# A change to a kernel

A Trainium2 kernel in Tile. Each change is traced through the code before it is run; then its result is given, and at the end why.

## The inputs

From the reference program:

~~~python
D_MODEL = 1024
BATCH = 1
SEQ = 512
DEPTH = 2
CHUNK = 64
MEM_LEN = 256
POOL_GROUPS = 4
POOL_WINDOWS = (2, 4, 8, 16)
POOL_WIDTH = D_MODEL // 2
POOL_GC = POOL_WIDTH // POOL_GROUPS
N_HEADS = 8
HEAD_DIM = 64
ATTN_WIDTH = N_HEADS * HEAD_DIM
IDX_HEADS = 8
IDX_DIM = 64
TOPK_MAX = 256
Q_BLOCK = 128
ATTN_SCALE = HEAD_DIM ** -0.5
IDX_W_SCALE = (IDX_DIM ** -0.5) * (IDX_HEADS ** -0.5)
MEM_HEADS = 4
MEM_HEAD_DIM = 128
MEM_WIDTH = MEM_HEADS * MEM_HEAD_DIM
MEM_SCALE = MEM_HEAD_DIM ** -0.5
N_BRANCH = 3
REL_BUCKETS = 32
REL_MAX_DIST = 1024
EPS = 1e-6
NEG = -1e30
IN_SPLITS = (POOL_WIDTH, POOL_WIDTH,
             ATTN_WIDTH, ATTN_WIDTH, ATTN_WIDTH, ATTN_WIDTH,
             IDX_HEADS * IDX_DIM, IDX_DIM, IDX_HEADS,
             MEM_WIDTH, MEM_WIDTH,
             N_BRANCH * D_MODEL)
IN_COLS = sum(IN_SPLITS)
kernel_name = "hybrid_pool_dsa_mem_gated_trunk"
_drawn_inputs = setup_inputs
def setup_inputs(seed: int = 0) -> dict:
    key = jax.random.key(seed)
    ks = jax.random.split(key, 14)
    f32 = jnp.float32
    nrm = lambda k, shape, scale: jax.random.normal(k, shape, f32) * scale
    return {
        "x": nrm(ks[0], (BATCH, SEQ, D_MODEL), 1.0),
        "mem": nrm(ks[1], (BATCH, MEM_LEN, D_MODEL), 1.0),
        "norm_g": 1.0 + nrm(ks[2], (DEPTH, D_MODEL), 0.02),
        "w_in": nrm(ks[3], (DEPTH, D_MODEL, IN_COLS), D_MODEL ** -0.5),
        "pool_w": nrm(ks[4], (DEPTH, POOL_GROUPS, POOL_GC, POOL_GC), POOL_GC ** -0.5),
        "pool_scale": 1.0 + nrm(ks[5], (DEPTH, POOL_WIDTH), 0.02),
        "mem_norm_g": 1.0 + nrm(ks[6], (DEPTH, D_MODEL), 0.02),
        "w_mem_kv": nrm(ks[7], (DEPTH, D_MODEL, 2 * MEM_WIDTH), D_MODEL ** -0.5),
        "w_branch": nrm(ks[8], (DEPTH, N_BRANCH, POOL_WIDTH, D_MODEL), POOL_WIDTH ** -0.5),
        "w_out": nrm(ks[9], (DEPTH, D_MODEL, D_MODEL), D_MODEL ** -0.5),
        "rel_bias": nrm(ks[10], (REL_BUCKETS, N_HEADS), 0.5),
        "final_g": 1.0 + nrm(ks[11], (D_MODEL,), 0.02),
    }
def setup_inputs(seed=0):
    import zlib
    import numpy as np
    out = dict(_drawn_inputs(seed))
    spreads = {}
    factors = {'norm_g': 3.569, 'pool_scale': 6.372, 'mem_norm_g': 8.0, 'final_g': 2.829}
    for name, (base, spread) in spreads.items():
        noise = np.random.default_rng([zlib.crc32(name.encode()), seed]).standard_normal(out[name].shape)
        drawn = base * np.exp(spread * noise) if base else spread * noise
        out[name] = __import__('jax').numpy.asarray(drawn.astype(out[name].dtype))
    for name, factor in factors.items():
        out[name] = (out[name] * factor).astype(out[name].dtype)
    return out
~~~

## The kernel

This version passes the check below.

~~~python
from contextlib import ExitStack
import numpy as np
import concourse.bass as bass
import concourse.tile as tile
from concourse import mybir
from concourse.masks import make_identity
from concourse._compat import with_exitstack
F32 = mybir.dt.float32
F32R = mybir.dt.float32r
AF = mybir.ActivationFunctionType
ALU = mybir.AluOpType
AX = mybir.AxisListType
PSUM = bass.MemoryType.PSUM
DRAM = bass.MemoryType.DRAM
P = 128
D = 1024
S = 512
M = 256
DEPTH = 2
KT = D // P
H = 8
DH = 64
MH = 4
TOPK = 128
NQ = S // P
EPS = 1e-6
NEG = -1e30
TAKEN = -3e38
ATTN_SCALE = 64 ** -0.5
IDX_W_SCALE = (64 ** -0.5) * (8 ** -0.5)
MEM_SCALE = 128 ** -0.5
NREL = 640
C_PU, C_PZ, C_AQ, C_AK, C_AV, C_AZ = 0, 512, 1024, 1536, 2048, 2560
C_IQ, C_IK, C_MQ, C_MZ, C_G = 3072, 3584, 3656, 4168, 4680
TILED = (("iq", C_IQ, 4), ("mq", C_MQ, 4), ("pu", C_PU, 4), ("aq", C_AQ, 4), ("ak", C_AK, 4),
         ("mz", C_MZ, 4), ("pz", C_PZ, 4), ("az", C_AZ, 4), ("g0", C_G, 8), ("g1", C_G + 1024, 8),
         ("g2", C_G + 2048, 8))
TILE_AT = {}
_n = 0
for _name, _c, _k in TILED:
    TILE_AT[_name] = _n
    _n += _k
N_TILED = _n
G_NORM, G_MEM, G_POOL, G_FINAL = 0, 8, 16, 40
@with_exitstack
def kernel_body(
    ctx: ExitStack,
    tc: tile.TileContext,
    xT: bass.AP,
    memT: bass.AP,
    small: bass.AP,
    w_tiled: bass.AP,
    w_idx: bass.AP,
    w_av: bass.AP,
    w_pool: bass.AP,
    w_mk: bass.AP,
    w_mv: bass.AP,
    w_br: bass.AP,
    w_out: bass.AP,
    rel_bias: bass.AP,
    onehot: bass.AP,
    out: bass.AP,
):
    nc = tc.nc
    V, A, G, T = nc.vector, nc.scalar, nc.gpsimd, nc.tensor
    cpool = ctx.enter_context(tc.tile_pool(name="cpool", bufs=1))
    keep = ctx.enter_context(tc.tile_pool(name="keep", bufs=1))
    wpool = ctx.enter_context(tc.tile_pool(name="wpool", bufs=3))
    work = ctx.enter_context(tc.tile_pool(name="work", bufs=2))
    dram = ctx.enter_context(tc.tile_pool(name="dram", bufs=1, space=DRAM))
    psum = ctx.enter_context(tc.tile_pool(name="psum", bufs=1, space=PSUM))
    count = [0]
    on_pe, on_pool, on_act, on_dve, on_sp = [], [], [], [], []
    def matmul(*a, **kw):
        on_pe[:] = [T.matmul(*a, **kw)]
    def behind_pe():
        return tc.issue_after(on_pe[0].ins)
    def nm(base):
        count[0] += 1
        return f"{base}_{count[0]}"
    N_S2 = 56
    SH1, PUMP1, PUMP2 = 0, 2, 9
    IQ_AT = (2, 3)
    MS = (2, 4, 5)
    def s2(base, dt=F32, shape=(P, S)):
        return work.tile(list(shape), dt, tag="s2", name=nm(base), bufs=N_S2)
    def wide(base):
        return work.tile([P, 1280], F32, tag="wide", name=nm(base), bufs=3)
    def small_tile(base, shape, dt=F32, bufs=6):
        return work.tile(list(shape), dt, tag=base, name=nm(base), bufs=bufs)
    PSUM_BUFS = {"pj": 3, "at": 2, "tr": 2, "pv": 1}
    def bank(tag, shape=(P, S)):
        return psum.tile(list(shape), F32, tag=tag, name=nm(tag), bufs=PSUM_BUFS[tag])
    def pj():
        return bank("pj")
    ident = cpool.tile([P, P], F32, tag="ident", name="ident")
    make_identity(nc, ident)
    ones = cpool.tile([P, 1], F32, tag="ones", name="ones")
    G.memset(ones, 1.0)
    mhalf = cpool.tile([P, 4], F32, tag="mhalf", name="mhalf")
    G.memset(mhalf, -0.5)
    warm = cpool.tile([P, 4], F32, tag="warm", name="warm")
    mask0 = cpool.tile([P, P], F32, tag="mask0", name="mask0")
    G.memset(mask0, 0.0)
    G.memset(mask0[0:64, 64:128], NEG)
    gains = cpool.tile([P, 48], F32, tag="gains", name="gains")
    edge = cpool.tile([P, 4, 16], F32, tag="edge", name="edge")
    for g in range(4):
        w = 2 << g
        for t in range(16):
            G.memset(edge[:, g, t:t + 1], float(np.float32(w) / np.float32(min(t + 1, w))))
    h_hi = [keep.tile([P, S], F32R, tag=f"hh{k}", name=f"hh{k}") for k in range(KT)]
    h_lo = [keep.tile([P, S], F32R, tag=f"hl{k}", name=f"hl{k}") for k in range(KT)]
    mem_row = cpool.tile([P, M], F32, tag="mem_row", name="mem_row")
    mem_col = cpool.tile([P, 4], F32, tag="mem_col", name="mem_col")
    pool_share = [0, 0]
    def sub_lo(out_lo, src, hi):
        pool_share[0] += pool_share[1]
        eng = V
        if pool_share[0] >= 4:
            pool_share[0] -= 4
            eng = G
        eng.tensor_sub(out_lo, src, hi)
    def split(hi, lo, src):
        A.copy(hi, src)
        return V.tensor_sub(lo, src, hi)
    def split_scaled(hi, lo, src, scale):
        on_act[:] = [A.mul(hi, src, scale)]
        return V.scalar_tensor_tensor(lo, src, scale, hi.bitcast(F32), op0=ALU.mult, op1=ALU.subtract)
    def chunk(src, n=1024, eng=None):
        raw = wpool.tile([P, 1024], F32, tag="wraw", name=nm("wraw"), bufs=3)
        nc.sync.dma_start(raw[:, :n], src)
        hi = wpool.tile([P, 1024], F32R, tag="whi", name=nm("whi"), bufs=3)
        lo = wpool.tile([P, 1024], F32R, tag="wlo", name=nm("wlo"), bufs=3)
        A.copy(hi[:, :n], raw[:, :n])
        if eng is None:
            sub_lo(lo[:, :n], raw[:, :n], hi[:, :n])
        else:
            eng.tensor_sub(lo[:, :n], raw[:, :n], hi[:, :n])
        return hi, lo
    def mm3(ps, w_hi, w_lo, r_hi, r_lo, start, stop):
        matmul(ps, w_hi, r_hi, start=start, stop=False)
        matmul(ps, w_hi, r_lo, start=False, stop=False)
        matmul(ps, w_lo, r_hi, start=False, stop=stop)
    def mm3v(ps, t_hi, t_lo, w_hi, w_lo, start, stop):
        matmul(ps, t_hi, w_hi, start=start, stop=False)
        matmul(ps, t_hi, w_lo, start=False, stop=False)
        matmul(ps, t_lo, w_hi, start=False, stop=stop)
    def project(c, r_hi, r_lo, nk=KT, off=0, m=P, c0=0, n=S, out=None):
        hi, lo = c
        ps = pj() if out is None else out
        for k in range(nk):
            a = slice(off + k * m, off + k * m + m)
            mm3(ps[:m, :n], hi[:, a], lo[:, a], r_hi[k][:, c0:c0 + n], r_lo[k][:, c0:c0 + n],
                k == 0, k == nk - 1)
        return ps
    def tiled(l, name, i, c0=0, n=S, out=None):
        return project(chunk(w_tiled[l, TILE_AT[name] + i]), h_hi, h_lo, c0=c0, n=n, out=out)
    def square_sums(col, sq, nb, start, stop):
        for b in range(nb):
            matmul(col[:, b:b + 1], sq[:, b * P:(b + 1) * P], ones, start=start and b == 0, stop=stop,
                     skip_group_check=True)
    def rstd_cols(col, nb, r):
        v = small_tile("rs_v", [P, 4])
        V.tensor_scalar(v[:, :nb], col[:, :nb], 1.0 / D, EPS, op0=ALU.mult, op1=ALU.add)
        on_pool[:] = [G.tensor_tensor(r[:, :nb], v[:, :nb], mhalf[:, :nb], op=ALU.pow)]
    def spread(r, nb):
        pb = bank("at")
        for b in range(nb):
            matmul(pb[:, b * P:(b + 1) * P], r[:, b:b + 1].to_broadcast([P, P]), ident,
                     start=True, stop=True)
        return pb
    def norm_add(sums, k, xk, n=S, apart=KT - 1):
        sq = s2("sq")[:, :n]
        on_act[:] = [A.activation(sq, xk, AF.Square)]
        last = on_act[0]
        if k not in (0, apart):
            last = V.tensor_add(sums[0], sums[0], sq)
        else:
            sums.append(sq)
        return last
    def norm_cols(sums, nb=NQ):
        col = bank("tr")
        for i, sq in enumerate(sums):
            square_sums(col, sq, nb, i == 0, i == len(sums) - 1)
        r = small_tile("rs_r", [P, 4])
        rstd_cols(col, nb, r)
        return r
    def norm_x(l, x, pb):
        for k in range(KT):
            hf = s2("hf")
            g = 20 * l + G_NORM + k
            V.scalar_tensor_tensor(hf, x[k], gains[:, g:g + 1], pb, op0=ALU.mult, op1=ALU.mult)
            A.copy(h_hi[k], hf)
            V.tensor_sub(h_lo[k], hf, h_hi[k])
    def load_mem(ks=range(0, KT, 2)):
        ms = []
        for k in ks:
            t = s2("mem", shape=(P, 2, M))
            on_sp[:] = [nc.sync.dma_start(t, memT[k * P:(k + 2) * P, :].rearrange("(a p) m -> p a m", p=P))]
            ms.append(t)
        return ms
    def mem_parts(l, m, k):
        hi = s2("memh", F32R, (P, 2, M))
        lo = s2("meml", F32R, (P, 2, M))
        for a in range(2):
            g = 20 * l + G_MEM + k + a
            on_dve[:] = [split_scaled(hi[:, a, :], lo[:, a, :], m[:, a, :], gains[:, g:g + 1])]
        return [hi[:, 0, :], hi[:, 1, :]], [lo[:, 0, :], lo[:, 1, :]]
    def mem_k(l, h, mh, ml, c, banks):
        if h % 2 == 0:
            banks.append(pj())
        project(c, mh, ml, n=M, out=banks[-1][:, h % 2 * M:h % 2 * M + M])
    def mem_k_norm(banks):
        fs = []
        for ps in banks:
            fs.append(s2("mkf", shape=(P, 2, M)))
            V.tensor_mul(fs[-1], ps.rearrange("p (a m) -> p a m", a=2),
                         mem_row[:, None, :].to_broadcast([P, 2, M]))
        return fs
    def mem_k_end(fs):
        mk = []
        for f in fs:
            hi = s2("mkh", F32R, (P, 2, M))
            lo = s2("mkl", F32R, (P, 2, M))
            split(hi, lo, f)
            mk += [(hi[:, 0, :], lo[:, 0, :]), (hi[:, 1, :], lo[:, 1, :])]
        return mk
    def mem_v(l, c, b, mh, ml, part, pv):
        hi, lo = part
        for a in range(2):
            k = 2 * c + a
            w = slice(a * 512, a * 512 + 512)
            tk = slice(b * P, b * P + P)
            mm3v(pv[b], mh[k][:, tk], ml[k][:, tk], hi[:, w], lo[:, w], k == 0, k == KT - 1)
    def mem_v_end(pv):
        mv = []
        for b in range(2):
            hi = s2("mvh", F32R)
            lo = s2("mvl", F32R)
            split_scaled(hi, lo, pv[b], mem_col[:, b:b + 1])
            mv.append((hi, lo))
        return mv
    nc.scalar.dma_start(gains, small)
    A.activation(warm, mhalf, AF.Square)
    raw, hi, lo = (wpool.tile([P, 1024], t, tag=g, name=nm(g), bufs=3)
                   for t, g in ((F32, "wraw"), (F32R, "whi"), (F32R, "wlo")))
    mem0, mh, ml = [], [], []
    for i in range(2):
        c = slice(i * 512, (i + 1) * 512)
        mem0 += load_mem((4 * i,))
        nc.sync.dma_start(raw[:, c], w_mk[0, 0, :, c])
        mem0 += load_mem((4 * i + 2,))
        for k in (4 * i, 4 * i + 2):
            a, b = mem_parts(0, mem0[k // 2], k)
            mh += a
            ml += b
            if k == 4 * i:
                A.copy(hi[:, c], raw[:, c])
                V.tensor_sub(lo[:, c], raw[:, c], hi[:, c])
    first = [(hi, lo)]
    with tc.issue_after(on_sp[0].ins), tc.issue_after(on_act[0].ins), tc.issue_after(on_dve[0].ins):
        first += [chunk(w_mk[0, 1], eng=V)]
    sq = []
    for k in range(0, KT, 2):
        sq.append(s2("sq", shape=(P, 2, M)))
        G.tensor_mul(sq[-1], mem0[k // 2], mem0[k // 2])
        if k > 0:
            G.tensor_add(sq[0], sq[0], sq[-1])
    x = [s2("x") for _ in range(KT)]
    def load_x(*ks):
        for k in ks:
            last = nc.sync.dma_start(x[k], xT[k * P:(k + 1) * P, :])
        return tc.issue_after(last.ins)
    sums = []
    with load_x(0, 1):
        first.append(chunk(w_mk[0, 2], eng=V))
        behind = load_x(2, 3, 4)
    for k in range(3):
        norm_add(sums, k, x[k])
    with behind, tc.issue_after(on_act[0].ins):
        first.append(chunk(w_mk[0, 3], eng=V))
        behind = load_x(5, 6, 7)
    for k in range(3, 7):
        last = norm_add(sums, k, x[k])
    norm_add(sums, 7, x[7])
    banks, pv = [], [pj(), bank("pv")]
    mem_k(0, 0, mh, ml, first[0], banks)
    for h in (1, 2):
        with behind_pe():
            mem_k(0, h, mh, ml, first[h], banks)
    with behind_pe():
        col = bank("tr")
        for a in range(2):
            square_sums(col, sq[0][:, a, :], 2, a == 0, a == 1)
    with behind, tc.issue_after(last.ins), tc.issue_after(on_act[0].ins):
        rstd_cols(col, 2, mem_col)
        parts_v = [chunk(w_mv[0, c], eng=V) for c in range(2)]
    with behind_pe():
        mem_k(0, 3, mh, ml, first[3], banks)
    with behind_pe():
        r = norm_cols(sums)
    with behind_pe():
        mem_v(0, 0, 0, mh, ml, parts_v[0], pv)
    with behind_pe():
        pb = spread(r, NQ)
    with behind_pe():
        V.tensor_copy(mem_row, spread(mem_col, 2)[:, :M])
    with behind_pe():
        mem_v(0, 0, 1, mh, ml, parts_v[0], pv)
    mkf = mem_k_norm(banks)
    with tc.issue_after(on_pool[0].ins):
        parts_v += [chunk(w_mv[0, c], eng=G) for c in (2, 3)]
    with behind_pe():
        for c in range(1, 4):
            for b in range(2):
                mem_v(0, c, b, mh, ml, parts_v[c], pv)
    norm_x(0, x, pb)
    mk = mem_k_end(mkf)
    mv = mem_v_end(pv)
    bias_one = dram.tile([H, NREL], F32, name="bias_one")
    bias_row = dram.tile([H, P, NREL], F32, name="bias_row")
    x1 = dram.tile([D, S], F32, name="x1")
    def bias_heads():
        oh = wide("oh")[:32, :NREL]
        br = wide("br")[:H, :NREL]
        rb = small_tile("rb", [32, H], bufs=1)
        nc.sync.dma_start(oh, onehot)
        nc.sync.dma_start(rb, rel_bias)
        for i in range(2):
            c = slice(i * 320, (i + 1) * 320)
            ps = bank("at")
            matmul(ps[:H, :320], rb, oh[:, c], start=True, stop=True)
            A.copy(br[:, c], ps[:H, :320])
        nc.sync.dma_start(bias_one, br)
    def bias_rows():
        for h in range(H):
            nc.sync.dma_start(bias_row[h], bass.AP(tensor=bias_one.tensor, offset=bias_one.offset + h * NREL,
                                                   ap=[[0, P], [1, NREL]]))
    def rel_tile(h):
        e = s2("rel")
        nc.sync.dma_start(e, bass.AP(tensor=bias_row.tensor, offset=bias_row.offset + h * P * NREL + 127,
                                     ap=[[NREL - 1, P], [1, 512]]))
        return e
    background = []
    def pump(n, behind):
        n = min(n, len(background))
        if n:
            with tc.issue_after(behind.ins):
                for _ in range(n):
                    background.pop(0)()
    for l in range(DEPTH):
        pool_share[1] = 1
        ps = project(chunk(w_idx[l], 8 * 72, eng=G), h_hi, h_lo, m=72)
        ik_hi = s2("ikh", F32R)
        ik_lo = s2("ikl", F32R)
        for o in (0, 64):
            A.copy(ik_hi[o:o + 64, :], ps[0:64, :])
            V.tensor_sub(ik_lo[o:o + 64, :], ps[0:64, :], ik_hi[0:64, :])
        iw_row = s2("iwr")
        A.mul(iw_row[0:8, :], ps[64:72, :], IDX_W_SCALE)
        iw = small_tile("iw", [P, 3, 8], bufs=2)
        pt = bank("tr")
        for b in range(3):
            T.transpose(pt[:, b * 8:b * 8 + 8], iw_row[0:8, (b + 1) * P:(b + 2) * P], ident[0:8, 0:8])
        V.tensor_copy(iw.rearrange("p a b -> p (a b)"), pt[:, :24])
        def stack_pair(ps, n, scale=None):
            out2 = []
            for e in range(2):
                t = s2("stk", F32R)
                a, b = slice(64 * e, 64 * e + 64), slice(64 - 64 * e, 128 - 64 * e)
                if scale is None:
                    A.copy(t[a, :n], ps[a, :n])
                    V.tensor_sub(t[b, :n], ps[a, :n], t[a, :n])
                else:
                    A.mul(t[a, :n], ps[a, :n], scale)
                    V.scalar_tensor_tensor(t[b, :n], ps[a, :n], scale, t[a, :n].bitcast(F32),
                                           op0=ALU.mult, op1=ALU.subtract)
                out2.append(t)
            return out2
        iq = []
        for i in range(4):
            iq += stack_pair(tiled(l, "iq", i, c0=P, n=S - P, out=bank("at") if i in IQ_AT else None), S - P)
        vt = []
        pv = [pj(), pj(), pj(), bank("pv")]
        def values(c, i, part):
            hi, lo = part
            b, a = divmod(i, 2)
            k = 2 * c + a
            w = slice(a * 512, a * 512 + 512)
            tk = slice(b * P, b * P + P)
            mm3v(pv[b], h_hi[k][:, tk], h_lo[k][:, tk], hi[:, w], lo[:, w], k == 0, k == KT - 1)
        score = {}
        def index_score(qb, h):
            n = (qb + 1) * P
            if h == 0:
                score[qb] = s2("acc")
            acc = score[qb][:, :n]
            ps = bank("at")
            q = iq[h][:, (qb - 1) * P:qb * P]
            matmul(ps[:, :n], q, ik_hi[:, :n], start=True, stop=False)
            matmul(ps[:, :n], q, ik_lo[:, :n], start=False, stop=True)
            r = s2("relu")
            A.activation(r[:, :n], ps[:, :n], AF.Relu)
            w = iw[:, qb - 1, h:h + 1]
            if h == 0:
                V.tensor_scalar(acc, r[:, :n], w, None, op0=ALU.mult)
            else:
                V.scalar_tensor_tensor(acc, r[:, :n], w, acc, op0=ALU.mult, op1=ALU.add)
            if h == 7:
                G.memset(acc[0:64, n - 64:n], NEG)
        part = chunk(w_av[l, 0])
        for i in range(8):
            values(0, i, part)
        if l == 0:
            bias_heads()
        for qb in range(1, NQ):
            part = chunk(w_av[l, qb])
            for h in range(8):
                index_score(qb, h)
                values(qb, h, part)
        for b in range(NQ):
            t2 = []
            for g in range(2):
                t = s2("v", F32R, (P, 4, P))
                src = pv[b][:, g * 256:(g + 1) * 256].rearrange("p (h d) -> p h d", d=DH)
                A.copy(t[:, :, 0:64], src)
                V.tensor_sub(t[:, :, 64:128], src, t[:, :, 0:64])
                t2.append(t)
            vt.append(t2)
        def topk_round(qb, r):
            n = (qb + 1) * P
            a = score[qb]
            m8 = small_tile("m8", [P, 8])
            V.max(m8, a[:, :n])
            V.match_replace(out=a[:, :n], in_to_replace=m8, in_values=a[:, :n], imm_value=TAKEN)
        def mask_of(qb):
            n = (qb + 1) * P
            a = score[qb]
            V.tensor_scalar(a[:, :n], a[:, :n], TAKEN, NEG, op0=ALU.not_equal, op1=ALU.mult)
            G.memset(a[0:64, n - 64:n], NEG)
        for r in range(TOPK // 8):
            for qb in (1, 2, 3):
                background.append(lambda qb=qb, r=r: topk_round(qb, r))
        for qb in (1, 2, 3):
            background.append(lambda qb=qb: mask_of(qb))
        def to_keys(col_of, kb, qbs, col0, hi, lo):
            pt = bank("tr")
            for i, qb in enumerate(qbs):
                T.transpose(pt[:, i * P:(i + 1) * P], col_of(qb, kb), ident)
            n = len(qbs) * P
            A.copy(hi[:, col0:col0 + n], pt[:, :n])
            V.tensor_sub(lo[:, col0:col0 + n], pt[:, :n], hi[:, col0:col0 + n])
        def parts(base):
            return (work.tile([P, 1408], F32R, tag="pth", name=nm(base + "h"), bufs=2),
                    work.tile([P, 1408], F32R, tag="ptl", name=nm(base + "l"), bufs=2))
        y, yh, yl = {}, {}, {}
        mqs, pms, mps = {}, {}, {}
        def mq_tile(h):
            hi = s2("mqh", F32R)
            lo = s2("mql", F32R)
            mqs[h] = hi, lo
            return split(hi, lo, tiled(l, "mq", h, out=bank("at") if h == 0 else None))
        def mem_soft(h):
            mq_hi, mq_lo = mqs.pop(h)
            st = small_tile("mst", [P, 4, 4], bufs=4)
            pms[h] = []
            for g in range(2):
                ps = bank("at")
                for a in range(2):
                    tk = slice((2 * g + a) * P, (2 * g + a + 1) * P)
                    o = ps[:, a * M:(a + 1) * M]
                    matmul(o, mq_hi[:, tk], mk[h][0], start=True, stop=False)
                    matmul(o, mq_hi[:, tk], mk[h][1], start=False, stop=False)
                    matmul(o, mq_lo[:, tk], mk[h][0], start=False, stop=True)
                V.tensor_reduce(st[:, 0, 2 * g:2 * g + 2], ps.rearrange("p (a m) -> p a m", a=2),
                                op=ALU.max, axis=AX.X)
                V.tensor_scalar(st[:, 1, 2 * g:2 * g + 2], st[:, 0, 2 * g:2 * g + 2], -MEM_SCALE, None,
                                op0=ALU.mult)
                pp = s2("pm")
                for a in range(2):
                    i = 2 * g + a
                    A.activation(pp[:, a * M:(a + 1) * M], ps[:, a * M:(a + 1) * M], AF.Exp,
                                 bias=st[:, 1, i:i + 1], scale=MEM_SCALE, accum_out=st[:, 2, i:i + 1])
                V.reciprocal(st[:, 3, 2 * g:2 * g + 2], st[:, 2, 2 * g:2 * g + 2])
                for a in range(2):
                    i = 2 * g + a
                    V.tensor_scalar(pp[:, a * M:(a + 1) * M], pp[:, a * M:(a + 1) * M],
                                    st[:, 3, i:i + 1], None, op0=ALU.mult)
                    pms[h].append(pp[:, a * M:(a + 1) * M])
        def mem_turn(h):
            pm = pms.pop(h)
            hi, lo = parts("pm")
            for mb in range(2):
                to_keys(lambda qb, kb: pm[qb][:, kb * P:(kb + 1) * P], mb, range(NQ), mb * S, hi, lo)
            mps[h] = hi, lo
        def mem_mix(h):
            hi, lo = mps.pop(h)
            ps = bank("pv")
            for mb in range(2):
                w = slice(h * P, h * P + P)
                c = slice(mb * S, mb * S + S)
                mm3(ps, mv[mb][0][:, w], mv[mb][1][:, w], hi[:, c], lo[:, c], mb == 0, mb == 1)
            t = s2("ym")
            A.copy(t, ps)
            y["m", h] = t
        pw = s2("pw", shape=(P, 4, P))
        nc.sync.dma_start(pw, w_pool[l].rearrange("p (g d) -> p g d", g=4))
        pw_hi = s2("pwh", F32R, (P, 4, P))
        pw_lo = s2("pwl", F32R, (P, 4, P))
        A.copy(pw_hi, pw)
        G.tensor_sub(pw_lo, pw, pw_hi)
        pools, pls = {}, {}
        def pool_tile(g):
            ps = tiled(l, "pu", g)
            u = wide("pu")
            G.memset(u[:, 0:16], 0.0)
            A.copy(u[:, 16:16 + S], ps)
            uw = s2("uw")
            A.mul(uw, ps, float(2 << g))
            cur = u
            step = 1
            for i in range(g + 1):
                nxt = wide("ps")
                if i < g:
                    G.memset(nxt[:, 0:16], 0.0)
                G.tensor_add(nxt[:, 16:16 + S], cur[:, 16:16 + S], cur[:, 16 - step:16 + S - step])
                cur = nxt
                step *= 2
            G.tensor_mul(cur[:, 16:32], cur[:, 16:32], edge[:, g, :])
            d = s2("pd")
            G.tensor_sub(d, cur[:, 16:16 + S], uw)
            pools[g] = d
        def pool_split(g):
            hi = s2("plh", F32R)
            lo = s2("pll", F32R)
            pls[g] = hi, lo
            split_scaled(hi, lo, pools.pop(g), 1.0 / (2 << g))
        def pool_mix(g):
            hi, lo = pls.pop(g)
            ps = bank("pv")
            mm3(ps, pw_hi[:, g, :], pw_lo[:, g, :], hi, lo, True, True)
            t = s2("yp")
            A.mul(t, ps, gains[:, 20 * l + G_POOL + g:20 * l + G_POOL + g + 1])
            y["p", g] = t
        def z_tile(b, i):
            ps = tiled(l, b + "z", i)
            t = s2("z")
            A.activation(t, ps, AF.Tanh, scale=0.5)
            V.scalar_tensor_tensor(t, t, 1.0, ps, op0=ALU.add, op1=ALU.mult)
            V.tensor_mul(t, t, y.pop((b, i)))
            yh[b, i] = s2("yh", F32R)
            yl[b, i] = s2("yl", F32R)
            return split_scaled(yh[b, i], yl[b, i], t, 0.5)
        acc, gate = {}, {}
        mg_hi, mg_lo = {}, {}
        def gate_tile(bi, j):
            ps = tiled(l, f"g{bi}", j)
            s = s2("sg")
            A.activation(s, ps, AF.Tanh, scale=0.5)
            gate[bi, j] = s
        def branch_tile(bi, jp):
            b = "pam"[bi]
            c = chunk(w_br[l, bi, jp])
            for a in range(2):
                j = 2 * jp + a
                s = gate.pop((bi, j))
                ps = project(c, [yh[b, i] for i in range(4)], [yl[b, i] for i in range(4)], nk=4, off=a * 512)
                last = V.scalar_tensor_tensor(s, s, 1.0, ps, op0=ALU.add, op1=ALU.mult)
                if j not in acc:
                    acc[j] = s
                else:
                    G.tensor_add(acc[j], acc[j], s)
            return last
        def merge(j):
            mg_hi[j] = s2("mgh", F32R)
            mg_lo[j] = s2("mgl", F32R)
            split_scaled(mg_hi[j], mg_lo[j], acc[j], 0.5)
        def branch_units(bi):
            out = []
            for jp in range(4):
                out += [lambda j=2 * jp + a: gate_tile(bi, j) for a in range(2)]
                out.append(lambda jp=jp: branch_tile(bi, jp))
            return out
        qs, khs, kls = {}, {}, {}
        def q_pair(i):
            qs[2 * i], qs[2 * i + 1] = stack_pair(tiled(l, "aq", i), S, ATTN_SCALE)
        def k_pair(i):
            ps = tiled(l, "ak", i)
            for e in range(2):
                kh = s2("kh", F32R)
                kl = s2("kl", F32R)
                a, b = slice(64 * e, 64 * e + 64), slice(64 - 64 * e, 128 - 64 * e)
                A.copy(kh[a, :], ps[a, :])
                A.copy(kh[b, :], ps[a, :])
                V.tensor_sub(kl[a, :], ps[a, :], kh[a, :])
                V.tensor_sub(kl[b, :], ps[a, :], kh[a, :])
                khs[2 * i + e], kls[2 * i + e] = kh, kl
        probs, pts = {}, {}
        Q_COL = (0, 128, 384, 768)
        def bias_of(h):
            rel = rel_tile(h)
            p = wide("p")
            for qb in range(NQ):
                n = (qb + 1) * P
                mb = mask0 if qb == 0 else score[qb]
                G.tensor_add(p[:, Q_COL[qb]:Q_COL[qb] + n], rel[:, 512 - n:512], mb[:, :n])
            probs[h] = p
        def soft(h, qbs):
            p = probs[h]
            st = small_tile("ast", [P, 3, 4], bufs=6)
            for qb in qbs:
                n = (qb + 1) * P
                nn = max(n, 256)
                ps = bank("at")
                q = qs[h][:, qb * P:(qb + 1) * P]
                matmul(ps[:, :nn], q, khs[h][:, :nn], start=True, stop=False)
                matmul(ps[:, :nn], q, kls[h][:, :nn], start=False, stop=True)
                pq = p[:, Q_COL[qb]:Q_COL[qb] + n]
                V.tensor_tensor_reduce(out=pq, in0=ps[:, :n], in1=pq, op0=ALU.add, op1=ALU.min,
                                       scale=-1.0, scalar=3e38, accum_out=st[:, 0, qb:qb + 1])
                A.activation(pq, pq, AF.Exp, bias=st[:, 0, qb:qb + 1], scale=-1.0,
                             accum_out=st[:, 1, qb:qb + 1])
                V.reciprocal(st[:, 2, qb:qb + 1], st[:, 1, qb:qb + 1])
                V.tensor_scalar(pq, pq, st[:, 2, qb:qb + 1], None, op0=ALU.mult)
        KEY_COL = (0, 512, 896, 1152)
        def turn(h, kbs):
            p = probs[h]
            if h not in pts:
                pts[h] = parts("pt")
                for t in pts[h]:
                    G.memset(t[:, 1152:1280].bitcast(F32), 0.0)
            hi, lo = pts[h]
            def col_of(qb, kb):
                c = Q_COL[qb] + kb * P
                return p[:, c:c + P]
            for kb in kbs:
                to_keys(col_of, kb, range(kb, NQ), (0, 512, 896, 1280)[kb], hi, lo)
        def mix(h):
            hi, lo = pts.pop(h)
            ps = bank("pv")
            e = h % 2
            for kb in range(NQ):
                q0 = min(kb, 2) * P
                w = vt[kb][h // 4][:, h % 4, :]
                for part in (hi, lo):
                    matmul(ps[:, q0:S], w, part[:, KEY_COL[kb]:KEY_COL[kb] + S - q0],
                             start=kb == 0 and part is hi, stop=kb == NQ - 1 and part is lo)
            if e == 0:
                y["a", h // 2] = s2("ya")
            t = s2("yt")
            a, b = slice(64 * e, 64 * e + 64), slice(64 - 64 * e, 128 - 64 * e)
            A.copy(t[a, :], ps[b, :])
            V.tensor_add(y["a", h // 2][a, :], ps[a, :], t[a, :])
        pool_share[1] = SH1
        units, after = [], {}
        for i in range(4):
            units += [lambda i=i: mq_tile(i), lambda i=i: pool_tile(3 - i)]
            for n, f in ((MS[0], lambda i=i: mem_soft(i)), (MS[1], lambda i=i: mem_turn(i)), (MS[2], lambda i=i: mem_mix(i)),
                         (4, lambda i=i: pool_split(3 - i)), (6, lambda i=i: pool_mix(3 - i))):
                after.setdefault(2 * i + n, []).append(f)
        units += [lambda b=b, i=i: z_tile(b, 3 - i if b == "p" else i) for b in "mp" for i in range(4)]
        for n, u in enumerate(units):
            for f in after.get(n, ()):
                f()
            last = u()
            if last:
                pump(PUMP1, last)
        if l == 0:
            bias_rows()
        for f in branch_units(0):
            last = f()
            if last:
                pump(PUMP2, last)
        q_pair(0)
        k_pair(0)
        while background:
            background.pop(0)()
        bias_of(0)
        pool_share[1] = 0
        fill = branch_units(2)
        def filler(i, pair):
            if i % 2 == 0 and i < 6:
                pair(i // 2 + 1)
            elif fill:
                fill.pop(0)()
        for i in range(H + 1):
            if i < H:
                soft(i, (0, 1))
                if i + 1 < H:
                    bias_of(i + 1)
            filler(i, q_pair)
            if i < H:
                soft(i, (2, 3))
            if i > 1:
                mix(i - 2)
            if i > 0:
                turn(i - 1, (0, 1))
            filler(i, k_pair)
            if i > 0:
                turn(i - 1, (2, 3))
        filler(H + 1, None)
        mix(H - 1)
        while fill:
            fill.pop(0)()
        for i in range(4):
            z_tile("a", i)
        if l + 1 < DEPTH:
            mh, ml = [], []
            for i, m in enumerate(load_mem()):
                a, b = mem_parts(l + 1, m, 2 * i)
                mh += a
                ml += b
        for jp in range(4):
            for a in range(2):
                gate_tile(1, 2 * jp + a)
            branch_tile(1, jp)
            for a in range(2):
                merge(2 * jp + a)
        x = []
        sums, first = [], []
        src = xT if l == 0 else x1
        for j in range(KT):
            x.append(s2("x"))
            nc.sync.dma_start(x[j], src[j * P:(j + 1) * P, :])
        mg = [mg_hi[k] for k in range(KT)], [mg_lo[k] for k in range(KT)]
        if l + 1 < DEPTH:
            for j in range(KT):
                ps = project(chunk(w_out[l, j]), *mg)
                V.tensor_add(x[j], x[j], ps)
                nc.scalar.dma_start(x1[j * P:(j + 1) * P, :], x[j])
                norm_add(sums, j, x[j], apart=None)
            banks = []
            mem_k(l + 1, 0, mh, ml, chunk(w_mk[l + 1, 0], eng=G), banks)
            c1, c2 = (chunk(w_mk[l + 1, h], eng=G) for h in (1, 2))
            with behind_pe():
                r = norm_cols(sums)
            with behind_pe():
                mem_k(l + 1, 1, mh, ml, c1, banks)
            with behind_pe():
                pb = spread(r, NQ)
            norm_x(l + 1, x, pb)
            mem_k(l + 1, 2, mh, ml, c2, banks)
            mem_k(l + 1, 3, mh, ml, chunk(w_mk[l + 1, 3], eng=G), banks)
            mk = mem_k_end(mem_k_norm(banks))
            pv = [pj(), bank("pv")]
            for c in range(4):
                part = chunk(w_mv[l + 1, c], eng=G)
                for b in range(2):
                    mem_v(l + 1, c, b, mh, ml, part, pv)
            mv = mem_v_end(pv)
    sums = {0: [], 1: []}
    def last_tile(j, c, halves):
        c0, n = halves[0] * 256, len(halves) * 256
        ps = project(c, *mg, c0=c0, n=n)
        xj = x[j][:, c0:c0 + n]
        V.tensor_add(xj, xj, ps[:, :n])
        for i in halves:
            norm_add(sums[i], counts[i], x[j][:, i * 256:i * 256 + 256], 256)
            counts[i] += 1
        A.mul(xj, xj, gains[:, G_FINAL + j:G_FINAL + j + 1])
    def finish(half, r):
        c = slice(half * 256, half * 256 + 256)
        pb = spread(r, 2)
        if half == 0:
            pbs = s2("pbs")
            A.copy(pbs[:, :256], pb[:, :256])
        for k in (0, 2, 6, 4):
            o = s2("o", shape=(P, 2, 256))
            for a in range(2):
                if k == 6 and half == 0:
                    G.tensor_mul(o[:, a, :], x[k + a][:, c], pbs[:, :256])
                else:
                    V.tensor_mul(o[:, a, :], x[k + a][:, c], pb[:, :256])
            nc.sync.dma_start(out[k * P:(k + 2) * P, c].rearrange("(a p) t -> p a t", p=P), o)
    counts = [0, 0]
    for j in range(KT - 3):
        last_tile(j, chunk(w_out[l, j]), (0, 1))
    tail = [(j, chunk(w_out[l, j])) for j in range(KT - 3, KT)]
    for j, c in tail:
        last_tile(j, c, (0,))
    last_tile(*tail[2], (1,))
    r = norm_cols(sums[0], 2)
    last_tile(*tail[1], (1,))
    finish(0, r)
    last_tile(*tail[0], (1,))
    finish(1, norm_cols(sums[1], 2))
def _bucket_onehot():
    rel = np.arange(NREL) - 511
    n = np.abs(rel)
    large = 8 + (np.log(np.maximum(n, 1).astype(np.float32) / np.float32(8)) / np.float32(np.log(128.0))
                 * np.float32(8)).astype(np.int32)
    b = np.where(rel > 0, 16, 0) + np.where(n < 8, n, np.minimum(large, 15))
    return (np.arange(32)[:, None] == b[None, :]).astype(np.float32)
def kernel(x, mem, norm_g, w_in, pool_w, pool_scale, mem_norm_g, w_mem_kv, w_branch, w_out, rel_bias,
           final_g):
    import concourse.bacc as bacc
    from concourse.bass_utils import run_bass_kernel_spmd
    def arr(a):
        return np.ascontiguousarray(np.asarray(a))
    x, mem, norm_g, w_in, pool_w, pool_scale, mem_norm_g, w_mem_kv, w_branch, w_out, rel_bias, final_g = (
        np.asarray(a) for a in (x, mem, norm_g, w_in, pool_w, pool_scale, mem_norm_g, w_mem_kv, w_branch,
                                w_out, rel_bias, final_g))
    L = DEPTH
    def cols(w, c, n, k):
        t = w[:, :, c:c + n * P].reshape(L, k, P, n, P).transpose(0, 3, 2, 1, 4)
        return t.reshape(L, n, P, k * P)
    def rows(w):
        return w.reshape(L, 4, 2, P, 512).transpose(0, 1, 3, 2, 4).reshape(L, 4, P, 1024)
    def per_part(g):
        return g.reshape(-1, P).T
    arrays = {
        "xT": arr(x[0].T),
        "memT": arr(mem[0].T),
        "small": arr(np.concatenate(
            [per_part(g) for l in range(L) for g in (norm_g[l], mem_norm_g[l], pool_scale[l])]
            + [per_part(final_g)], axis=1)),
        "w_tiled": arr(np.concatenate([cols(w_in, c, n, KT) for _, c, n in TILED], axis=1)),
        "w_idx": arr(w_in[:, :, C_IK:C_IK + 72].reshape(L, KT, P, 72).transpose(0, 2, 1, 3).reshape(L, P, KT * 72)),
        "w_av": arr(rows(w_in[:, :, C_AV:C_AV + 512])),
        "w_pool": arr(pool_w.transpose(0, 2, 1, 3).reshape(L, P, 512)),
        "w_mk": arr(cols(w_mem_kv, 0, 4, KT)),
        "w_mv": arr(rows(w_mem_kv[:, :, 512:])),
        "w_br": arr(w_branch.reshape(L, 3, 4, P, 4, 2, P).transpose(0, 1, 4, 3, 5, 2, 6).reshape(L, 3, 4, P, 1024)),
        "w_out": arr(cols(w_out, 0, 8, KT)),
        "rel_bias": arr(rel_bias),
        "onehot": _bucket_onehot(),
    }
    nc = bacc.Bacc("TRN2", target_bir_lowering=False, num_devices=1, dynamic_dma_scratch_size=1024)
    args = [nc.dram_tensor(f"in_{n}", a.shape, mybir.dt.from_np(a.dtype), kind="ExternalInput").ap()
            for n, a in arrays.items()]
    out = nc.dram_tensor("out_T", (D, S), F32, kind="ExternalOutput").ap()
    with tile.TileContext(nc) as tc:
        kernel_body(tc, *args, out)
    r = run_bass_kernel_spmd(nc, [{f"in_{n}": a for n, a in arrays.items()}], core_ids=[0])
    return np.ascontiguousarray(r.results[0]["out_T"].T)[None]
~~~

## The check

Each version is built for the chip and then run in the instruction-level simulator with its race detector on. The run must end, and the outputs must be finite and agree with the reference within bounds. A version can fail by a data race, a semaphore race, a deadlock, NaN or inf, wrong values, a read of memory that it has not written, or a refusal by the build. The simulator fills memory that was never written with NaN and refuses most reads of bytes that still belong to an earlier tile. Tile gives a tile its slot at its first write; tiles of one tag take their slots in the order in which the code first writes them, while other ready work may be reordered; a deadlock over slots is found when the kernel is built.

## Change 1, to the kernel above

~~~diff
--- before.py
+++ after.py
@@ -78,7 +78,7 @@
     def nm(base):
         count[0] += 1
         return f"{base}_{count[0]}"
-    N_S2 = 56
+    N_S2 = 34
     SH1, PUMP1, PUMP2 = 0, 2, 9
     IQ_AT = (2, 3)
     MS = (2, 4, 5)
~~~

### Trace

1. The diff has one hunk: `N_S2 = 56` becomes `N_S2 = 34`. It is read in `s2`, as `bufs=N_S2` for tag `s2` in pool `work`. It alters the number of 2 KiB slots (112 KiB to 68 KiB per partition). No PSUM bank, shape, index or explicit semaphore is edited.

2. Space: every `s2` shape used is at most 512 elements of 4 bytes, e.g. `(P, 2, M)`, `(P, 4, P)`, `(P, S)`. The SBUF demand falls by 22 slots of 2 KiB, so room is no concern. The question is whether 34 slots cover the tiles that are alive together in first-write order.

3. Start of layer 0. `load_mem` makes 4 tiles and `mem_parts` makes 4 hi plus 4 lo: 12. `sq` adds 4, of which three die after `G.tensor_add(sq[0], sq[0], sq[-1])`; by then the mem tiles have had their last reads too. `x` adds 8, `sums` 2 and a passing square. That is 12 + 4 + 8 + 3 = 27 even with nothing released. Later come `mkf` 2, `mk` 4, `mv` 4 and `hf`, while the mem tiles, squares and x die. This part closes under 34.

4. Index phase. `mk` holds 4 (two banks, hi and lo) and `mv` 4. `ik_hi`, `ik_lo` are 2, `iq` is 8, `score` 3, and a `relu` passes through: about 22. The `vt` list then takes 4 x 2 = 8 tiles, when `iq` has had its last reader in `index_score(3, 7)`. This closes as well.

5. Memory and pool units. The long-lived set entering them is `mk` 4, `mv` 4, `score` 3, `vt` 8, `pw_hi` and `pw_lo` 2: 21. Short-lived `mqh`/`mql`, `pm`, `uw`, `pd`, `plh`/`pll` and the `y` tiles come on top, so the level is near 34. Each of these has a consumer in nearby units; an exact peak is not needed if a later one is plain.

6. After the eight `z_tile` calls for "m" and "p". `z_tile` leaves `yh[b, i]` and `yl[b, i]`: 4 x 2 for "m" and 4 x 2 for "p", that is 16. `mk` has its last reader in `mem_soft(3)`, `mv` in `mem_mix(3)`, `pw_hi` in `pool_mix(0)`. Alive: `score` 3 + `vt` 8 + 16 = 27. Seven slots remain.

7. Does `branch_units(0)` fit in seven? `gate_tile` takes `s = s2("sg")`, and `branch_tile` keeps it: `if j not in acc: acc[j] = s`. `acc[j]` is read for the last time in `merge(j)`, near the end of the layer. So each j costs one lasting slot. Trip jp=0: j=0, 1, level 29. Trip jp=1: 31. Trip jp=2: 33. Trip jp=3: j=6 brings 34, and the `A.activation(s, ps, AF.Tanh, scale=0.5)` of j=7 needs a 35th slot.

8. Can any of the 34 be released first? The "p" `yh`/`yl` are read by `branch_tile(0, 3)`, which also reads the gate of j=7; that branch runs both halves, and i=0..3 of each pair are read by the a=1 half, which follows. The "m" pairs are read by `branch_units(2)`, whose gates are first written later under the same tag. `score` is read in `bias_of` through h=7, each call first writing a `rel` tile of tag `s2`. `vt` is read by `mix(7)`, after further `qs`, `kh`, `kl` tiles. `acc` waits for `merge`, after the second and third branch gates.

9. Could reordering rescue it? First writes within one tag follow code order, so no later `s2` tile can pass the gate of j=7. Each release in step 8 lies behind that gate's own use or behind a later `s2` first write. The wait is a cycle on every schedule.

10. A second place: after the first branch, `score` 3 + `vt` 8 + "m" 8 + `acc` 8 = 27. `q_pair(0)` adds 2 and `k_pair(0)` 4: 33. `rel` makes 34; then the second pair's 6 tiles would join while pair 0 is still wanted by `soft(0, (2, 3))`. This overflows too, by more than one slot.

11. Weighing: no data hazard arises, since a missing slot produces waiting and no overlap. The earliest plainly certain fault is the eighth gate of the first branch, with 35 tiles wanted for 34 slots and no release possible. The forecast is a slot deadlock, to be found when the kernel is built.

Verdict before the run: it deadlocks (chance of passing: 2 in 100).

### Result

The version deadlocked.

~~~text
DeadlockException: Deadlock detected!
Tile pth_653_3372 (needed by I-3374, InstMemset from kernel.py::632) is waiting for a slot of tag 'pth' of pool 'work' (bufs=2); all of that tag's slots are held by pth_596_3075, pth_624_3221.
Tile ptl_654_3373 (needed by I-3375, InstMemset from kernel.py::632) is waiting for a slot of tag 'ptl' of pool 'work' (bufs=2); all of that tag's slots are held by ptl_597_3076, ptl_625_3222.
Tile rel_584_3005 (needed by I-3006, InstDMACopy from kernel.py::342) is waiting for a slot of tag 's2' of pool 'work' (bufs=34); all of that tag's slots are held by acc_134_781, acc_154_861, acc_174_941, kh_575_2969, kh_577_2975, kl_576_2970, kl_578_2976, sg_408_2054, sg_413_2087, sg_432_2181, sg_437_2214, sg_456_2308, sg_461_2341, sg_477_2432, sg_482_2465, stk_559_2887, stk_560_2890, v_191_1015, v_192_1018, v_193_1021, v_194_1024, v_195_1027, v_196_1030, v_197_1033, v_198_1036, ya_565_2917, yh_323_1640, yh_334_1694, yh_351_1765, yh_362_1819, yl_324_1641, yl_335_1695, yl_352_1766, yl_363_1820 [cut]
Tile at_619_3194 (needed by I-3195, InstMatmult from kernel.py::75) is waiting for a slot of tag 'at' of pool 'psum' (bufs=2); all of that tag's slots are held by at_608_3135, at_609_3142.
Tile pv_621_3208 (needed by I-3209, InstMatmult from kernel.py::75) is waiting for a slot of tag 'pv' of pool 'psum' (bufs=1); all of that tag's slots are held by pv_594_3063.
Tile pj_646_3318 (needed by I-3319, InstMatmult from kernel.py::75) is waiting for a slot of tag 'pj' of pool 'psum' (bufs=3); all of that tag's slots are held by pj_603_3098, pj_615_3162, pj_631_3244.
Tile whi_685_3536 (needed by I-3538, InstTensorCopy from kernel.py::135) is waiting for a slot of tag 'whi' of pool 'wpool' (bufs=3); all of that tag's slots are held by whi_644_3314, whi_658_3391, whi_670_3458.
[cut]
~~~

## Trying a fix

rel_584 waits for tag s2, whose 34 slots hold 3 acc (the scores), 8 v, 8 yh/yl, 8 sg, 2 stk, 2 kh, 2 kl and ya_565. Counting names from sg_482 makes rel_584 the tile of bias_of(4), written in trip i=3. Eight sg show that steps 7 to 9 err: the matmuls of project do not read the last gate, so the "p" pairs could go first. Step 10 has the right region. The holders are pair 2, read by soft(4) and soft(5), and tiles needed until mix, z_tile, branch 2 or merge. `N_S2 = 34` is the fault. A repair has to supply the program-order peak there: 27 lasting, 2 branch-2 gates, 3 of head 3, 6 of pair 2, 1 ya, 1 rel: 40.

~~~diff
--- before.py
+++ after.py
@@ -79,5 +79,5 @@
         count[0] += 1
         return f"{base}_{count[0]}"
-    N_S2 = 34
+    N_S2 = 42
     SH1, PUMP1, PUMP2 = 0, 2, 9
     IQ_AT = (2, 3)
~~~

With 42 slots the earliest unfinished instruction in code order always finds its s2 slot, since 40 is the largest count found: rel in trip i=3, and again around trip i=5. The memory and pool units reach about 33, the first branch 35, the merge and x phase about 34. Fourteen slots, 28 KiB per partition, stay saved against 56. The risks are a miscount beyond the two spare slots or a hazard in the altered schedule; both look small. Chance of passing: 93 in 100.

The patched version passed the check.

The run confirms that 42 slots suffice in `s2`; it was not run on a chip. The patch cures the fault for the check and adds no ordering. It gives up 8 of the 22 slots that the change saved. "A repair has to supply the program-order peak" is too strong: 40 covers code order, but work run ahead had already freed head 3 and the gates, so the least passing count is untested. "Steps 7 to 9 err" is too wide: the counts of step 7 and the readers named in step 8 hold in code order, and the false conclusion is drawn in step 9. The list of holders also leaves out what keeps the three scores: `bias_of` reads them through head 7.

## Why change 1 failed

A tag needs enough slots for the next first write in code order to proceed after every release that needs no later tile of that tag. The stated slot order gives this rule, and the message shows the resulting wait: the stalled `rel` feeds `probs[4]`, without which `soft(4)` cannot free the three tiles of its head. Before the change, `N_S2 = 56` left room for that `rel` and for the tiles behind it.

On a chip. The build stops while the instructions are being ordered, so no program exists and nothing reaches a chip.

The trace in hindsight. Slot exhaustion in `s2` was right, but the first place named was wrong. Step 9 decided it. Its claim "Each release in step 8 lies behind that gate's own use or behind a later `s2` first write" is false for the "p" `yh`/`yl`: the matmuls of `branch_tile(0, 3)` need `pj` banks but no gate, so those 8 slots free first. The conclusion of step 9 ("a cycle on every schedule") and the place named in step 11 ("the eighth gate of the first branch", with "no release possible") fall with it. In step 3, "even with nothing released" is also false: the 27 counts one passing square, and all eight squares of `x` would make 32, which is still under 34. Step 10 has the right base of 27, but "the second pair's 6 tiles would join while pair 0 is still wanted" is false: in code order only the two `stk` tiles of that pair come before `soft(0, (2, 3))`. Nor is there a stall: `soft(0)` and `soft(1)` take no `s2` slot and free their heads, and even the third pair got its slots.

To carry over. When the slot count of a shared tag is cut, count the live tiles at each first write, and first let run every reader that needs no new tile of that tag, itself, through its inputs or through an order edge such as `tc.issue_after`, and that can get its slots of other tags, such as matmuls into free PSUM banks. The first tile that still has no slot is the stall.
